# A change to a kernel

A Trainium2 kernel in Tile. Each change is traced through the code before it is run; then its result is given, and at the end why.

## The inputs

From the reference program:

~~~python
D_MODEL = 1024
BATCH = 1
SEQ = 256
DEPTH = 1
EPS = 1e-6
CONV_WIDTH = D_MODEL
CONV_K = 3
GDN_HEADS = 8
GDN_DK = 128
GDN_DV = 128
GDN_CONV_K = 4
GDN_CHUNK = 64
GDN_QK = GDN_HEADS * GDN_DK
GDN_VW = GDN_HEADS * GDN_DV
D_FF = 256 * ((8 * D_MODEL // 3 + 255) // 256)
FFN_CONV_K = 3
IN_SPLITS = (CONV_WIDTH, CONV_WIDTH, CONV_WIDTH, GDN_QK, GDN_QK, GDN_VW, GDN_VW, GDN_HEADS, GDN_HEADS, D_MODEL, D_MODEL)
IN_WIDTH = sum(IN_SPLITS)
N_HEADS_A = 8
HEAD_DIM_A = 64
ROPE_DIM_A = HEAD_DIM_A // 4
NOPE_DIM_A = HEAD_DIM_A - ROPE_DIM_A
KV_RANK = 128
IDX_HEADS = 8
IDX_DIM = 32
IDX_ROPE_DIM = IDX_DIM // 4
TOPK_MAX = 256
N_HEADS_B = 8
HEAD_DIM_B = 64
WIDTH_A = N_HEADS_A * HEAD_DIM_A
WIDTH_B = N_HEADS_B * HEAD_DIM_B
MIX_WIDTH = WIDTH_A + WIDTH_B
Q_BLOCK = 128
ROPE_THETA = 500000.0
PEER_HEADS = 8
N_KEYS = 128
N_EXPERTS = N_KEYS * N_KEYS
PEER_KEY_DIM = 128
PEER_TOPK = 16
PEER_CHUNK = 128
IN_COLS = sum(IN_SIZES)
_drawn_inputs = setup_inputs
def setup_inputs(seed=0):
    out = dict(first_inputs(seed))
    for name, value in second_inputs(seed + 1).items():
        if name != "x":
            out[name + "_2"] = value
    return out
def setup_inputs(seed=0):
    import zlib
    import numpy as np
    out = dict(_drawn_inputs(seed))
    spreads = {}
    factors = {'gdn_norm_g': 5.913,
     'norm_ffn_g': 3.335,
     'g_mix_2': 2.732,
     'g_kv_2': 7.882,
     'g_out_a_2': 8.0,
     'g_out_b_2': 8.0,
     'g_ffn_2': 5.813}
    for name, (base, spread) in spreads.items():
        noise = np.random.default_rng([zlib.crc32(name.encode()), seed]).standard_normal(out[name].shape)
        drawn = base * np.exp(spread * noise) if base else spread * noise
        out[name] = jnp.asarray(drawn.astype(out[name].dtype))
    for name, factor in factors.items():
        out[name] = (out[name] * factor).astype(out[name].dtype)
    return out
~~~

## The kernel

This version passes the check below. Parts that the changes do not touch are left out, as marked.

~~~python
import math
from contextlib import ExitStack
import concourse.bass as bass
import concourse.tile as tile
from concourse import mybir
from concourse._compat import with_exitstack
F32 = mybir.dt.float32
F32R = mybir.dt.float32r
F16 = mybir.dt.float16
I32 = mybir.dt.int32
U32 = mybir.dt.uint32
AF = mybir.ActivationFunctionType
OP = mybir.AluOpType
AX = mybir.AxisListType
PSUM = bass.MemoryType.PSUM
P = 128
S = 256
# ... lines 18 to 30 left out
CC = {"ident": (0, 128), "iota": (128, 128), "tri": (256, 128), "lvl": (384, 384), "cneg": (768, 512),
# ... lines 32 to 116 left out
    def add(self, gen, wait=0):
# ... lines 118 to 137 left out
    def add(self, gen, wait=0, rank=0):
# ... lines 139 to 147 left out
def tile_kernel(ctx: ExitStack, tc: tile.TileContext, a, out, dump=None):
# ... lines 149 to 197 left out
    nc.gpsimd.dma_start(cst, a["consts"][:, :256])
# ... lines 199 to 203 left out
    nc.gpsimd.dma_start(tri, a["consts"][:, CC["tri"][0]:CC["tri"][0] + P])
    ident, iota = (cst[:, CC[k][0]:CC[k][0] + 128] for k in ("ident", "iota"))
# ... lines 206 to 231 left out
    PIECES = (slice(0, 512), slice(512, 768), slice(768, 1024))
# ... lines 233 to 263 left out
    def gemm_a(act, o):
# ... lines 265 to 267 left out
        for kt in range(KT):
            if kt and kt % 2 == 0:
                W.mid()
            c = slice(kt * P, (kt + 1) * P)
            mm3(o, hi[:, c], lo[:, c], ah[:, kt, :], al[:, kt, :], kt == 0, kt == KT - 1)
    def gemm_a2(act, outs):
        parts = [W.get(), W.get()]
        ah, al = act
        for q in range(4):
            if q:
                W.mid()
            for o, (hi, lo) in zip(outs, parts):
                for kt in (2 * q, 2 * q + 1):
                    c = slice(kt * P, (kt + 1) * P)
                    mm3(o, hi[:, c], lo[:, c], ah[:, kt, :], al[:, kt, :], kt == 0, kt == KT - 1)
    def gemm_b(act, outs, k0, first, last, n=512):
        hi, lo = W.get()
        ah, al = act
        for kk in range(2):
            for t in range(2):
                if kk or t:
                    W.mid()
                ts = slice(t * P, (t + 1) * P)
                c = slice(kk * n, (kk + 1) * n)
# ... lines 292 to 310 left out
    def rows2(act, o, k0, t, first, last, n=512, c0=0):
        ts, c1 = slice(t * P, (t + 1) * P), c0 + o.shape[-1]
        return [(o, [a_[:, k0 + kk, ts] for a_ in act], slice(kk * n + c0, kk * n + c1), first and kk == 0, last and kk == 1)
                for kk in range(2)]
    def scaled(pool, x, r, name):
        xn = pool.tile([P, D], F32, name=name, tag="xn", bufs=2)
        for q in range(2):
            c, d = slice(q * 256, (q + 1) * 256), slice(512 + q * 256, 768 + q * 256)
# ... lines 319 to 321 left out
    def norm_fm(xn, pool, ps, tag, bufs, A, B, name, after=None, first=False, order=(0, 1)):
        pts = [ps.tile([P, 2, S], F32, tag=tag, bufs=bufs, name=f"{name}T{q}") for q in range(4)] if ps else tag
        for t, q in [(t, q) for t in order for q in range(4)] if not first else [(t, q) for q in range(4) for t in range(2)]:
            for kk in range(2):
                kt = 2 * q + kk
                nc.tensor.transpose(pts[q][:, kk, t * P:(t + 1) * P], xn[t][:, kt * P:(kt + 1) * P], ident)
        for q, pt in enumerate(pts):
            ks = slice(2 * q, 2 * q + 2)
# ... lines 330 to 333 left out
                for kk in range(2):
                    kt = 2 * q + kk
                    nc.vector.scalar_tensor_tensor(hl[:, kt], pt[:, kk], A[:, kt:kt + 1], hh[:, kt].bitcast(F32),
                                                   op0=OP.mult, op1=OP.subtract)
            else:
                f = pool.tile([P, 2, S], F32, tag="fmtmp", bufs=2, name=f"{name}f{q}")
                for kk in range(2):
                    kt = 2 * q + kk
                    if q % 2:
                        nc.scalar.activation(f[:, kk], pt[:, kk], AF.Identity, scale=A[:, kt:kt + 1], bias=B[:, kt:kt + 1])
                    else:
                        nc.vector.tensor_scalar(f[:, kk], pt[:, kk], A[:, kt:kt + 1], B[:, kt:kt + 1], op0=OP.mult, op1=OP.add)
                split_from(hh[:, ks], hl[:, ks], f)
            if after:
                after(q)
    def ada(chunks, bufs, acc, bank, pace, lag):
        todo = [(n, kt) for n in chunks for kt in range(8)]
        def load(i):
            if i < len(todo):
                n, kt = todo[i]
                nc.sync.dma_start(bufs[i % len(bufs)], a["w_ada"][n, kt])
        for i in range(len(bufs)):
            load(i)
        yield ADAL
        for i, (n, kt) in enumerate(todo):
            src = bufs[i % len(bufs)]
            if kt == 0:
                nc.vector.tensor_scalar(acc, src, cact[:, 0:1], None, op0=OP.mult)
            else:
                nc.vector.scalar_tensor_tensor(acc, src, cact[:, kt:kt + 1], acc, op0=OP.mult, op1=OP.add)
            if kt == 7 and n in (2, 5):
                nc.sync.dma_start(src[0:1], a["b_ada"][:, n * D:(n + 1) * D])
                yield 2 * lag
                nc.vector.tensor_add(acc[0:1], acc[0:1], src[0:1])
            load(i + len(bufs))
            yield pace if kt < 7 else pace + 4
            if kt < 7:
                continue
            if n in (2, 5):
                for q in range(2):
                    c = slice(q * 512, (q + 1) * 512)
                    pg = yield from bank(None)
                    nc.tensor.matmul(pg, ones, acc[:, c], start=True, stop=True)
                    yield lag
                    nc.scalar.activation(acc[:, c], pg, AF.Copy)
                    yield from bank(pg)
                    yield 2
                nc.gpsimd.dma_start(gdr[n // 3], acc)
                yield lag
            else:
                k = (0, 1, None, 2, 3)[n]
                m = mods[:, k * 8:k * 8 + 8]
                pm = yield from bank(None)
                for kk in range(8):
                    nc.tensor.matmul(pm[:, kk:kk + 1], acc[:, kk * P:(kk + 1) * P], ones[:, 0:1], start=True, stop=True)
                yield lag
                nc.vector.tensor_add(m, pm[:, 0:8], pc("bada", 8 * k, 8))
                yield from bank(pm)
                if k % 2:
                    nc.vector.scalar_tensor_tensor(m, m, 1.0, pc("gmix2" if k == 1 else "gffn2"), op0=OP.add, op1=OP.mult)
    with ExitStack() as b1:
        with ExitStack() as s1:
            ps = s1.enter_context(tc.tile_pool(name="psA", bufs=1, reuse_waits="tile", space=PSUM))
            warm = ps.tile([P, P], F32, tag="g", bufs=4, name="warm")
            keep_warm(warm, WARM)
            with tc.tile_pool(name="n1", bufs=1, reuse_waits="tile") as n1:
                jk = [n1.tile([P, D], F32, name=f"jk{t}") for t in range(2)]
                ss = n1.tile([P, 2], F32, name="ss")
                nc.scalar.activation(jk[0], xt[0], AF.Square, accum_out=ss[:, 0:1])
                nc.vector.scalar_tensor_tensor(jk[1], xt[1], 1.0, xt[1], op0=OP.mult, op1=OP.mult, accum_out=ss[:, 1:2])
                r = rsqrt_col(ss, 2, 1.0 / D, EPS, "h")
                W.start(-1)
                W.split()
                xn = [scaled(n1, xt[t], r[:, t:t + 1], f"h{t}") for t in range(2)]
                W.low()
                norm_fm(xn, n1, ps, "g", 4, pc("gmix1"), None, "h", lambda q: W.start(1 + q // 2) if q % 2 else None, True)
            op = b1.enter_context(tc.tile_pool(name="op", bufs=1, reuse_waits="tile"))
            yah = op.tile([P, KT, S], F32R, name="yah")
            yal = op.tile([P, KT, S], F32R, name="yal")
            ya = op.tile([P, KT, S], F32, name="ya")
# ... lines 414 to 421 stand in the diff
            vtm = gp.tile([P, 8, 2, P], F32, name="vtm")
            otm = vtm
            kd = gp.tile([P, 8, P], F32, name="kd")
            zs = gp.tile([P, 2, 8, P], F32, name="zs")
            ssq = gq.tile([P, 2, 2, 8], F32, name="ssq")
            def conv_fm(dst, src, wcols, K):
                nc.scalar.activation(dst, src, AF.Copy, scale=wcols[:, K - 1:K])
                for j in range(K - 2, -1, -1):
                    sh = K - 1 - j
                    nc.vector.scalar_tensor_tensor(dst[:, sh:], src[:, :S - sh], wcols[:, j:j + 1], dst[:, sh:],
                                                   op0=OP.mult, op1=OP.add)
            gcw = pc("gconv").rearrange("p (b k) -> p b k", k=4)
            def q1(pb, h, i):
                cv = gp.tile([P, S], F32, tag="cv", bufs=3, name=f"cv{h}_{i}")
                conv_fm(cv, pb, gcw[:, i * 8 + h, :], 4)
                W.later(1, q2, cv, h, i)
            def q2(cv, h, i):
                if i < 2:
                    dst = kq[:, h, :, 1 - i, :]
                else:
                    dst = gp.tile([P, 2, P], F32, tag="vf", bufs=3, name=f"vf{h}")
                nc.scalar.activation(dst, cv.rearrange("p (c t) -> p c t", c=2), AF.Silu)
                W.later(QLAG, q3, dst, h, i)
            def q3(src, h, i):
                pt = ps.tile([P, 2, P], F32, tag="s", bufs=4, name=f"pqt{h}_{i}")
                for c in range(2):
                    nc.tensor.transpose(pt[:, c, :], src[:, c, :], ident)
                W.later(1, q4, pt, h, i)
            def q4(pt, h, i):
                if i == 2:
                    nc.scalar.activation(vtm[:, h], pt, AF.Copy)
                    done["v"] += 1
                    if done["v"] == 8:
                        room[0] += 2
                    return
                for c in range(2):
                    junk = gp.tile([P, P], F32, tag="junk", bufs=2, name=f"jq{h}{i}{c}")
                    nc.scalar.activation(junk, pt[:, c], AF.Square, accum_out=ssq[:, i, c, h:h + 1])
                done["qk"] += 1
                if i == 1:
                    nc.scalar.activation(kd[:, h], pt[:, 0], AF.Copy)
            def z1(pz, n):
                for t in range(2):
                    zv = zs[:, t, 4 * n:4 * n + 4]
                    nc.scalar.activation(zv, pz[t].rearrange("p (h d) -> p h d", h=4), AF.Silu)
            abh = gq.tile([P, 8, 16], F32R, name="abh")
            abl = gq.tile([P, 8, 16], F32R, name="abl")
            sol, done = {}, {"qk": 0, "L": 0, "v": 0, "S": 0}
            room = [2]
            bg = Background(2)
            def bank(nm, n=4):
                assert room[0] >= 0
                return ps.tile([P, n, P], F32, tag="s", bufs=4, name=nm)
            def gate_columns():
                split_from(abh.rearrange("p a b -> p (a b)"), abl.rearrange("p a b -> p (a b)"), pc("wab"))
                yield 8
                pab = bank("pab").rearrange("p a b -> p (a b)")
                for kt in range(KT):
                    mm3(pab[:16, :S], abh[:, kt, :], abl[:, kt, :], hh[:, kt, :], hl[:, kt, :], kt == 0, kt == KT - 1)
                yield 4
                abT = gq.tile([16, S], F32, name="abT")
                nc.scalar.activation(abT, pab[:16, :S], AF.Copy)
                yield 4
                pt = bank("pabT")
                for t in range(2):
                    nc.tensor.transpose(pt[:, 0, t * 16:t * 16 + 16], abT[:, t * P:(t + 1) * P], ident[:16, :16])
                ptv = pt[:, 0, 0:32].rearrange("p (t x) -> p t x", t=2)
                yield 4
                beta = gq.tile([P, 2, 8], F32, name="beta")
                cs = gq.tile([P, 8], F32, name="cs")
                ae = gq.tile([P, 2, 8], F32, name="ae")
                sp = gq.tile([P, 2, 8], F32, name="sp")
                ea = gq.tile([P, 8], F32, name="ea")
                nc.vector.tensor_add(ae, ptv[:, :, 0:8], dtb[:, None, :].to_broadcast([P, 2, 8]))
                yield 4
                nc.scalar.activation(sp, ae, AF.Abs)
                nc.scalar.activation(beta, ptv[:, :, 8:16], AF.Exp, scale=-1.0)
                nc.scalar.activation(cs, pc("c"), AF.Exp, scale=-1.0)
                nc.scalar.activation(sp, sp, AF.Exp, scale=-1.0)
                nc.scalar.activation(ea, alog, AF.Exp)
# ... lines 502 to 509 left out
                gt = gq.tile([P, 2, 8], F32, name="gt")
                nc.vector.scalar_tensor_tensor(gt, sp, -1.0, ea[:, None, :].to_broadcast([P, 2, 8]),
# ... lines 512 to 518 left out
                gc = gq.tile([P, 2, 2, 8], F32, name="gc")
                nc.vector.tensor_copy(gc.rearrange("p a c h -> p (a c h)"), pgc[:, 0, 0:32])
                gcum, gtot = gc[:, 0], gc[:, 1]
                eg = gq.tile([P, 8], F32, name="eg")
                dk0 = gq.tile([P, 8], F32, name="dk0")
                nc.vector.tensor_sub(dk0, gtot[:, 0], gcum[:, 0])
                sol.update(beta=beta, eg=eg, dk0=dk0)
                for g in range(4):
# ... lines 527 to 530 left out
                    for c in range(2):
                        for i in range(2):
                            h = 2 * g + i
                            nc.tensor.matmul(pr[:, 2 * c + i], gt[:, c, h:h + 1].to_broadcast([P, P]), tri, start=True, stop=True)
                    yield 4
                    E = Ls[:, 4 * g:4 * g + 4]
                    for c in range(2):
                        nc.vector.tensor_tensor(E[:, 2 * c:2 * c + 2], pr[:, 2 * c:2 * c + 2],
                                                gcum[:, c, 2 * g:2 * g + 2, None].to_broadcast([P, 2, P]), op=OP.subtract)
# ... lines 540 to 554 left out
            def scores(g):
# ... lines 556 to 562 left out
                for c in range(2):
                    for i in range(2):
                        h = 2 * g + i
                        nc.tensor.matmul(pk[c][:, i], kq[:, h, c, 0, :], kq[:, h, c], start=True, stop=True)
                done["S"] += 1
                bkk = gq.tile([P, 2, 2], F32, tag="bkk", bufs=2, name=f"bkk{g}")
                nc.vector.tensor_scalar(bkk, ssq[:, 1, :, 2 * g:2 * g + 2], EPS, None, op0=OP.add)
                nc.vector.reciprocal(bkk, bkk)
                nc.vector.tensor_mul(bkk, bkk, sol["beta"][:, :, 2 * g:2 * g + 2])
                yield 3
                AT = gp.tile([P, 4, P], F32, tag="AT", bufs=4, name=f"AT{g}")
                ATs[g] = AT
                for c in range(2):
                    nc.vector.tensor_mul(AT[:, 2 * c:2 * c + 2], pk[c][:, :, 1, :], E[:, 2 * c:2 * c + 2])
                for c in range(2):
                    for i in range(2):
                        nc.vector.scalar_tensor_tensor(E[:, 2 * c + i], pk[c][:, i, 0, :], bkk[:, c, i:i + 1],
                                                       E[:, 2 * c + i], op0=OP.mult, op1=OP.mult)
                room[0] += 2
                yield 3
                nc.vector.tensor_mul(AT, AT, tri[:, None, :].to_broadcast([P, 4, P]))
                done["L"] += 1
            def norms():
                nc.vector.tensor_scalar(ssq, ssq, EPS, None, op0=OP.add)
                nc.scalar.activation(ssq, ssq, AF.Sqrt)
                yield 2
                rr = gq.tile([P, 2, 2, 8], F32, name="rr")
                nc.vector.reciprocal(rr, ssq)
                rq, rk = gq.tile([P, 2, 8], F32, name="rq"), rr[:, 1]
                bk = gq.tile([P, 2, 8], F32, name="bk")
                nbe = gq.tile([P, 8], F32, name="nbe")
                qe = gq.tile([P, 8], F32, name="qe")
                beta, eg = sol["beta"], sol["eg"]
                yield 1
                nc.vector.tensor_scalar(rq, rr[:, 0], 128.0 ** -0.5, None, op0=OP.mult)
                nc.vector.tensor_mul(bk, beta, rk)
                nc.vector.tensor_mul(qe, rq[:, 1], eg)
                nc.vector.tensor_mul(nbe, bk[:, 1], rk[:, 1])
                nc.vector.scalar_tensor_tensor(nbe, nbe, -1.0, eg, op0=OP.mult, op1=OP.mult)
                sol.update(rq=rq, bk=bk, nbe=nbe, qe=qe)
            a16 = gq.tile([P, 256], F32, name="a16")
            nc.gpsimd.dma_start(a16, a["consts"][:, CC["eye16"][0]:CC["eye16"][0] + 256])
            def solve():
                while done["L"] < 4:
                    yield 1
                bg.add(norms(), 6)
                yield XLAG
                d1 = dram.tile([16, P, 16], F32, name="ld1")
                d2 = dram.tile([16, P, 16], F32, name="ld2")
                for b in range(8):
                    r = slice(16 * b, 16 * b + 16)
                    nc.sync.dma_start(d1[:, r].rearrange("s p j -> p s j"), Ls[r, :, r])
                lb = gp.tile([P, 16, 16], F32, name="lb")
                nc.gpsimd.dma_start(lb.rearrange("p i j -> p (i j)"), d1.rearrange("s (b i) j -> (s b) (i j)", i=16))
                tb = gp.tile([P, 16, 16], F32, name="tb")
                nc.scalar.activation(tb.rearrange("p i j -> p (i j)"), a16, AF.Copy)
                yield 10
                for i in range(1, 16):
                    pr_ = gp.tile([P, 16, 16], F32, tag="tpr", bufs=1, name=f"tp{i}")
                    nc.vector.tensor_tensor(pr_[:, :i, :i], tb[:, 0:i, 0:i], lb[:, i, 0:i, None].to_broadcast([P, i, i]), op=OP.mult)
                    nc.vector.tensor_reduce(tb[:, i, 0:i], pr_[:, :i, :i].rearrange("p j k -> p k j"), axis=AX.X, op=OP.add,
                                            negate=True)
                    yield SOLVE[i // 4]
                nc.gpsimd.dma_start(d2.rearrange("s (b i) j -> (s b) (i j)", i=16), tb.rearrange("p i j -> p (i j)"))
                yield XLAG
                for b in range(8):
                    r = slice(16 * b, 16 * b + 16)
                    nc.sync.dma_start(Xs[r, :, r], d2[:, r].rearrange("s p j -> p s j"))
                yield 6
                for g in range(4):
                    bg.add(gdn(g), GSTEP * g)
            def gdn(g):
                hs = (2 * g, 2 * g + 1)
                sy = [(c, h) for c in range(2) for h in hs]
                L, AT, X = Ls[:, 4 * g:4 * g + 4], ATs[g], Xs[:, 4 * g:4 * g + 4]
                dk0 = sol["dk0"]
                def sb(nm, tag):
                    return gp.tile([P, 4, P], F32, tag=f"{tag}{g}", name=f"{nm}_{g}")
                def put(n=1):
                    while room[0] < n:
# ... lines 643 to 649 stand in the diff
                for i in range(4):
                    nc.tensor.transpose(py[:, i], X[:, i], ident)
                yield LAG
                Y = sb("Y", "Y")
                nc.scalar.activation(Y, py, AF.Copy)
# ... lines 655 to 688 stand in the diff
                        while done["v"] < 2 * g + 2 or "bk" not in sol:
                            yield 1
                        bk, rq, nbe, qe = (sol[n] for n in ("bk", "rq", "nbe", "qe"))
                        vb = sb("vb", "V")
                        for i, (c, h) in enumerate(sy):
                            nc.scalar.activation(vb[:, i], vtm[:, h, c], AF.Copy, scale=bk[:, c, h:h + 1])
                        for h in hs:
                            nc.scalar.activation(kd[:, h], kd[:, h], AF.Copy, scale=dk0[:, h:h + 1])
                yield from put()
                pu = bank(f"pu{g}", 2)
                for i in range(2):
                    nc.tensor.matmul(pu[:, i], Y[:, i], vb[:, i], start=True, stop=True)
                yield LAG
                U = X
                nc.scalar.activation(U[:, 0:2], pu, AF.Copy)
                room[0] += 1
                yield LAE
                yield from put()
                pS = bank(f"pS{g}")
                for i, h in enumerate(hs):
                    nc.tensor.matmul(pS[:, i], kd[:, h], U[:, i], start=True, stop=True)
                for i, h in enumerate(hs):
                    nc.tensor.matmul(pS[:, 2 + i], AT[:, i], U[:, i], start=True, stop=True)
                yield LAG
                St = gp.tile([P, 2, P], F32, tag="St", bufs=2, name=f"St{g}")
                nc.scalar.activation(St, pS[:, 0:2], AF.Copy)
                for i, h in enumerate(hs):
                    nc.scalar.activation(otm[:, h, 0], pS[:, 2 + i], AF.Copy, scale=rq[:, 0, h:h + 1])
                room[0] += 1
                yield LAE
                yield from put()
                pq = bank(f"pq{g}")
                for i, h in enumerate(hs):
                    nc.tensor.matmul(pq[:, i], kq[:, h, 1, 0, :], St[:, i], start=True, stop=True)
                for i, h in enumerate(hs):
                    nc.tensor.matmul(pq[:, 2 + i], kq[:, h, 1, 1, :], St[:, i], start=True, stop=True)
                yield LAG
                for i, h in enumerate(hs):
                    nc.vector.scalar_tensor_tensor(vb[:, 2 + i], pq[:, i], nbe[:, h:h + 1], vb[:, 2 + i],
                                                   op0=OP.mult, op1=OP.add)
                for i, h in enumerate(hs):
                    nc.scalar.activation(otm[:, h, 1], pq[:, 2 + i], AF.Copy, scale=qe[:, h:h + 1])
                room[0] += 1
                yield LAE
                yield from put()
                pu2 = bank(f"pv{g}", 2)
                for i in range(2):
                    nc.tensor.matmul(pu2[:, i], Y[:, 2 + i], vb[:, 2 + i], start=True, stop=True)
                yield LAG
                nc.scalar.activation(U[:, 2:4], pu2, AF.Copy)
                room[0] += 1
                yield LAE
                yield from put()
                po = bank(f"po{g}", 2)
                for i in range(2):
                    nc.tensor.matmul(po[:, i], AT[:, 2 + i], U[:, 2 + i], start=True, stop=True)
                yield LAG
                for i, h in enumerate(hs):
                    nc.vector.scalar_tensor_tensor(otm[:, h, 1], po[:, i], rq[:, 1, h:h + 1], otm[:, h, 1],
                                                   op0=OP.mult, op1=OP.add)
                room[0] += 1
                yield 2
                sso = gq.tile([P, 4], F32, tag="sso", bufs=2, name=f"sso{g}")
                for i, (c, h) in enumerate(sy):
                    junk = gp.tile([P, P], F32, tag="junk", bufs=2, name=f"jo{g}{i}")
                    nc.scalar.activation(junk, otm[:, h, c], AF.Square, accum_out=sso[:, i:i + 1])
                yield 2
                ro = rsqrt_col(sso, 4, 1.0 / P, EPS, f"ro{g}")
                yield 2
                for i, (c, h) in enumerate(sy):
                    nc.vector.scalar_tensor_tensor(otm[:, h, c], otm[:, h, c], ro[:, i:i + 1], zs[:, c, h],
                                                   op0=OP.mult, op1=OP.mult)
                yield LAE
                while "ya" not in done:
                    yield 1
                yield from put()
                pt = bank(f"pot{g}")
                for i in range(2):
                    for c in range(2):
                        nc.tensor.transpose(pt[:, 2 * i + c], otm[:, hs[i], c], ident)
# ... lines 769 to 815 left out
            def e1(pb, jj):
                sl = slice(2 * jj, 2 * jj + 2)
# ... lines 818 to 820 left out
            for n, j in ORDER:
# ... lines 822 to 826 left out
                elif n == "z":
                    nz, q = divmod(j, 4)
                    if q == 0:
                        pz = [bank_g(f"pz{nz}{t}", 512) for t in range(2)]
                    gemm_b(H, pz, 2 * q, q == 0, q == 3)
                    if q == 3:
                        W.later(1, z1, pz, nz)
# ... lines 834 to 857 left out
            def m1(pb, jj):
                sl = slice(2 * jj, 2 * jj + 2)
                nc.vector.tensor_mul(gb[:, sl], gb[:, sl], pb)
                W.later(1, m2, jj)
            def m2(jj):
                sl = slice(2 * jj, 2 * jj + 2)
# ... lines 864 to 877 left out
            pz = [[ps.tile([P, 512], F32, tag="g", bufs=4, name=f"pwo{n}{t}") for t in range(2)] for n in range(2)]
# ... lines 879 to 886 left out
            def end_o(p):
                if p == 0:
                    add_o(0, 2, pz[1][0], slice(512, 1024))
# ... lines 890 to 900 left out
            for q in range(4):
                gemm_b((mxh, mxl), pz[0], 2 * q, q == 0, q == 3)
            W.later(1, lambda: [add_o(t, 0, pz[0][t]) for t in range(2)] + [ssp[0].early(1)])
            gemm_b((mxh, mxl), pz[1], 0, True, (False, True))
            W.later(1, lambda: nc.vector.tensor_add(xt[1][:, 512:], xt[1][:, 512:], pz[1][1]))
            gemm_p(3, [lambda i: rows2((mxh, mxl), pz[1][0], 2 * i + 2, 0, False, i == 2)] +
# ... lines 907 to 912 left out
        with ExitStack() as s2:
            ps = s2.enter_context(tc.tile_pool(name="psF", bufs=1, reuse_waits="tile", space=PSUM))
# ... lines 915 to 978 left out
            for j in range(22):
# ... lines 980 to 988 left out
                for i in range(j - 3, j - 2) if 3 <= j < 20 else (17, 18) if j == 21 else ():
                    hi, lo = W.get()
                    uh, ul = uu.pop(i)
                    for t in range(2):
                        ts = slice(t * P, (t + 1) * P)
                        for n in range(2):
                            if t or n:
                                W.mid()
                            c = slice(n * 512, (n + 1) * 512)
# ... lines 998 to 1013 left out
            def y_trans(t):
                pts = []
                for q in range(2):
                    pt = ps.tile([P, 4, P], F32, tag="pu", bufs=4, name=f"yT{t}{q}")
                    for kk in range(4):
                        kt = 4 * q + kk
                        nc.tensor.transpose(pt[:, kk], wf[t][:, kt * P:(kt + 1) * P], ident)
# ... lines 1021 to 1034 left out
            def y_out(t, fs):
                for q, f in enumerate(fs):
                    sl = (slice(None), slice(4 * q, 4 * q + 4), slice(t * P, (t + 1) * P))
# ... lines 1038 to 1043 left out
            def end_f(p):
                half = slice(512, 1024)
# ... lines 1046 to 1070 left out
            gemm_p(3, [lambda i: [(pd[0][n], [u[:, :P] for u in uu[19 + i]], slice(n * 512, (n + 1) * 512), False, i == 2)
# ... lines 1072 to 1089 left out
    with ExitStack() as b2:
        ps = b2.enter_context(tc.tile_pool(name="psB", bufs=1, reuse_waits="tile", space=PSUM))
# ... lines 1092 to 1097 left out
        px = [pbank(f"px{t}") for t in range(2)]
        sbanks = [ps.tile([P, 512], F32, name=f"sb{i}") for i in range(4)]
# ... lines 1100 to 1112 left out
        nc.gpsimd.dma_start(cneg.rearrange("p a b -> p (a b)"), a["consts"][:, CC["cneg"][0]:CC["cneg"][0] + 512])
# ... lines 1114 to 1119 left out
        X = ap.tile([P, 2, 448], F32, name="X")
# ... lines 1121 to 1151 left out
        def index():
            yield from need(X=1, tables=1)
            ci, si = cn[:, :, 0:8:2], sn[:, :, 0:8:2]
            iq = X[:, :, 144:400].rearrange("p t (h d) -> p t h d", h=8)
            nc.scalar.activation(ik4[:, :, 0, 8:32], X[:, :, 408:432], AF.Copy)
            rope(ik4[:, :, 0, 0:4], ik4[:, :, 0, 4:8], X[:, :, 400:404], X[:, :, 404:408], ci, si, [P, 2, 4], "ik")
# ... lines 1158 to 1160 left out
            nc.vector.tensor_copy(ik4[:, :, 1:4, :], ik4[:, :, 0:1, :].to_broadcast([P, 2, 3, 32]))
            rope(iqr[:, :, :, 0:4], iqr[:, :, :, 4:8], iq[:, :, :, 0:4], iq[:, :, :, 4:8],
                 ci[:, :, None, :].to_broadcast([P, 2, 8, 4]), si[:, :, None, :].to_broadcast([P, 2, 8, 4]), [P, 2, 8, 4], "iq")
            nc.vector.tensor_scalar(iw, X[:, :, 432:440], 8.0 ** -0.5, None, op0=OP.mult)
            yield "PE"
            ptk = yield from sbank()
            for t in range(2):
                nc.tensor.transpose(ptk[:, t * P:(t + 1) * P], ik4[:, t].rearrange("p a b -> p (a b)"), ident)
            ptq = yield from sbank()
            for g in range(2):
                for t in range(2):
                    nc.tensor.transpose(ptq[:, g * S + t * P:g * S + (t + 1) * P],
                                        iqr[:, t, 4 * g:4 * g + 4, :].rearrange("p a b -> p (a b)"), ident)
# ... lines 1174 to 1179 left out
        def chosen(t):
            nk = (t + 1) * P
            rls = {}
            for h2 in range(4):
                pb2 = yield from sbank()
                pd2 = pb2.rearrange("p (a b) -> p a b", a=2)[:, :, :nk]
                r = slice(32 * h2, 32 * h2 + 32)
# ... lines 1187 to 1211 left out
        def latent():
            yield from need(X=1, tables=1)
            yield
            ss = ap.tile([P, 2], F32, name="lss")
            for t in range(2):
                nc.scalar.activation(latn[:, t], X[:, t, 0:128], AF.Square, accum_out=ss[:, t:t + 1])
# ... lines 1218 to 1220 left out
            for t in range(2):
                nc.scalar.activation(latn[:, t], X[:, t, 0:128], AF.Copy, scale=r[:, t:t + 1])
            rope(krp[:, :, 0, 48:56], krp[:, :, 0, 56:64], X[:, :, 128:136], X[:, :, 136:144], cn, sn, [P, 2, 8], "kr")
# ... lines 1224 to 1226 left out
            for t in range(2):
                nc.tensor.transpose(ptl[:, t * P:(t + 1) * P], latn[:, t], ident)
# ... lines 1229 to 1232 left out
            for j2 in range(2):
                pt = yield from sbank()
                for i in range(2):
                    j = 2 * j2 + i
                    c = slice(i * S, (i + 1) * S)
                    nc.tensor.matmul(pt[:, c], wuk[:, 2 * j:2 * j + 2, :].rearrange("p a b -> p (a b)"), latT, start=True, stop=False)
                    for t in range(2):
                        nc.tensor.matmul(pt[:, i * S + t * P:i * S + (t + 1) * P], krp[:, t].rearrange("p a b -> p (a b)"),
                                         ident, start=False, stop=(t == 1))
# ... lines 1242 to 1250 left out
        def forget():
            fl = ap.tile([P, 2, 8], F32, name="fl")
            ft = ap.tile([P, 2, 8], F32, name="ft")
            yield from need(X=1)
            nc.vector.tensor_add(fl, X[:, :, 440:448], bfg[:, None, :].to_broadcast([P, 2, 8]))
# ... lines 1256 to 1273 left out
        def queries():
# ... lines 1275 to 1277 left out
            rope(qr[:, :, :, 48:56], qr[:, :, :, 56:64], qa[:, :, :, 0:8], qa[:, :, :, 8:16],
                 cn[:, :, None, :].to_broadcast([P, 2, 8, 8]), sn[:, :, None, :].to_broadcast([P, 2, 8, 8]), [P, 2, 8, 8], "qr")
            yield "PE"
            for j2 in range(2):
                pt = yield from sbank()
                for i in range(2):
                    for t in range(2):
                        j = 2 * j2 + i
                        nc.tensor.transpose(pt[:, i * S + t * P:i * S + (t + 1) * P],
                                            qr[:, t, 2 * j:2 * j + 2, :].rearrange("p a b -> p (a b)"), ident)
# ... lines 1288 to 1297 left out
        def unit(b, t, heads):
# ... lines 1299 to 1306 left out
            for i, h in enumerate(heads):
                r = slice(64 * (h % 2), 64 * (h % 2) + 64)
# ... lines 1309 to 1311 left out
                if b == 1:
                    f0 = fm8[:, 0, h:h + 1].to_broadcast([P, P])
                    nc.tensor.matmul(o[:, :P], f0, tri, start=False, stop=(t == 0))
                    if t == 1:
                        nc.tensor.matmul(o[:, P:S], f0, ones, start=False, stop=False)
                        nc.tensor.matmul(o[:, P:S], fm8[:, 1, h:h + 1].to_broadcast([P, P]), tri, start=False, stop=True)
            yield 3
            if b == 0:
                nc.vector.tensor_tensor(lg, pl, addm[t][:, None, :nk].to_broadcast([P, m, nk]), op=OP.add)
# ... lines 1321 to 1326 left out
            nc.vector.tensor_reduce(mx[:, :m], lg, axis=AX.X, op=OP.max, negate=True)
# ... lines 1328 to 1335 left out
            for i in range(m):
                for s in range(n):
                    c = (i * n + s) * P
                    nc.tensor.transpose(pt[:, c:c + P], lg[:, i, s * P:(s + 1) * P], ident)
# ... lines 1340 to 1358 left out
        def mixed(b, t):
            ri = ap.tile([P, 8], F32, tag="ri", bufs=4, name=f"ri{b}{t}")
            nc.vector.reciprocal(ri, rsum[:, b, t])
            nc.vector.tensor_mul(oo[b][:, t].rearrange("p (h d) -> p h d", h=8),
                                 po_[b, t].rearrange("p (h d) -> p h d", h=8), ri[:, :, None].to_broadcast([P, 8, 64]))
# ... lines 1364 to 1374 left out
            for j in range(4):
                nc.tensor.transpose(pt[:, j], jk_[:, j * P:(j + 1) * P], ident)
            yield
            sl = (slice(None), slice(4 * b, 4 * b + 4), slice(t * P, (t + 1) * P))
# ... lines 1379 to 1402 left out
        pxs = [px[t][:, :448] for t in range(2)]
        for q in range(2):
            gemm_p(2, [lambda i, t=t: rows2(H, pxs[t], 4 * q + 2 * i, t, q == i == 0, q == i == 1, 448) for t in range(2)])
        def ex():
            for t in range(2):
                nc.scalar.activation(X[:, t], px[t][:, :448], AF.Copy)
            tell("X")
# ... lines 1410 to 1447 left out
            g = ap.tile([P, 512], F32, tag="of", bufs=2, name=f"gw{t}")[:, :c.stop - c.start]
# ... lines 1449 to 1460 left out
        pz = [[pbank(f"pwo{t}") for t in range(2)]]
        for q in range(2):
            gemm_b(H, pz[0], 2 * q, q == 0, False)
        until("O1", 2)
        pz.append(take(2))
        for q in range(2):
            gemm_b(H, pz[1], 2 * q, q == 0, (q == 1, False))
        W.later(1, lambda: res(pz[1][0], slice(512, 1024), 0))
# ... lines 1469 to 1473 left out
        def rest(i, n, t, c0=None):
            if n != i // 2:
                return []
            if c0 is None:
                return rows2(H, pz[n][t], 4 + 2 * (i % 2), t, False, i % 2 == 1)
            return rows2(H, ends[c0 // 256] if ends else pz[n][t][:, :S], 4 + 2 * (i % 2), t, i % 2 == 0, i % 2 == 1, 512, c0)
        def end_w(p):
            if p == 0:
                res_sq(1, 0, pz[0][1])
            if p == 1:
                ssp[1].early(1)
                res_sq(1, 2, pz[1][1], slice(512, 1024))
# ... lines 1486 to 1488 left out
            if p == 2:
                res_sq(0, 0, pz[0][0])
# ... lines 1491 to 1512 left out
    with ExitStack() as b3:
# ... lines 1514 to 1516 left out
        with ExitStack() as s4:
            rp = s4.enter_context(tc.tile_pool(name="rp", bufs=1, reuse_waits="tile"))
            ps = s4.enter_context(tc.tile_pool(name="psU", bufs=1, reuse_waits="tile", space=PSUM))
# ... lines 1520 to 1526 left out
            nc.scalar.activation(iota4, iota[:, :, None].to_broadcast([P, P, 4]), AF.Copy)
# ... lines 1528 to 1535 left out
            def router():
                keys = pc("keys")
                V = nc.vector
                ci, sh = (scratch(c, 1).rearrange("p (t h k) -> p t h k", t=2, h=8).bitcast(U32) for c in (126, 127))
                for h in range(8):
# ... lines 1541 to 1544 left out
                    for s in range(2):
                        r = slice(64 * s, 64 * s + 64)
# ... lines 1547 to 1556 left out
                    for r in range(2):
                        k = slice(8 * r, 8 * r + 8)
# ... lines 1559 to 1570 left out
                    for c0, a0, na, nb in ((0, 0, 1, 16), (16, 1, 3, 8), (40, 4, 4, 4), (56, 8, 8, 1)):
                        V.tensor_tensor(cand[:, :, c0:c0 + na * nb].rearrange("p t (a b) -> p t a b", a=na),
                                        vv[:, :, 0, a0:a0 + na, None].to_broadcast([P, 2, na, nb]),
                                        vv[:, :, 1, None, 0:nb].to_broadcast([P, 2, na, nb]), op=OP.add)
                    yield 600
                    for r in range(2):
                        k = slice(8 * r, 8 * r + 8)
                        for t in range(2):
                            V.max(bs[:, t, h, k], cand[:, t])
                        for t in range(2):
                            V.max_index(ci[:, t, h, k], bs[:, t, h, k], cand[:, t])
# ... lines 1582 to 1586 left out
                V.tensor_sub(ge, bs, bs[:, :, :, 0:1].to_broadcast([P, 2, 8, 16]))
                V.tensor_copy(cif, ci)
                V.tensor_scalar(sh, ci, 3, None, op0=OP.logical_shift_right)
# ... lines 1590 to 1593 left out
                V.tensor_scalar(sh, ci, 2, None, op0=OP.logical_shift_right)
# ... lines 1595 to 1603 left out
                V.tensor_reduce(sm, ge, axis=AX.X, op=OP.add)
# ... lines 1605 to 1608 left out
                V.tensor_mul(ge, ge, ri[:, :, :, None].to_broadcast([P, 2, 8, 16]))
                yield 1500
                for t in range(2):
                    nc.scalar.activation(idx[:, t], iif[:, t, :, :, 0:1].to_broadcast([P, 2, 8, 16]), AF.Copy)
                for j in range(1, 16):
# ... lines 1614 to 1616 left out
                    for t in range(2):
                        mk = scratch(120 + 2 * t + j % 2, 1).rearrange("p (s h k) -> p s h k", s=2, h=8).bitcast(U32)
                        V.copy_predicated(idx[:, t], mk, iif[:, t, :, :, j:j + 1].to_broadcast([P, 2, 8, 16]))
                    yield 1080
                pls = []
                for t in range(2):
                    pl = ps.tile([P, 3, P], F32, tag="s", bufs=5, name=f"psl{t}")
                    for k, s_ in enumerate((idx[:, t, 0], idx[:, t, 1], ge[:, t])):
                        nc.tensor.transpose(pl[:, k], s_.rearrange("p h k -> p (h k)"), ident)
                    pls.append(pl)
                yield 0
                for t in range(2):
                    c = slice(t * P, (t + 1) * P)
# ... lines 1630 to 1635 left out
                for step in range(66):
                    pay()
                    if step < 64:
                        ts = slice(4 * step, 4 * step + 4)
                        ab = rp.tile([P, 2, P, 4], F16, tag="ab", bufs=2, name=f"ab{step}")
                        gg = rp.tile([P, 2, P, 4], F16, tag="gg", bufs=2, name=f"gg{step}")
                        nc.vector.tensor_tensor(ab, iota4[:, None].to_broadcast([P, 2, P, 4]),
                                                i16[:, :, None, ts].to_broadcast([P, 2, P, 4]), op=OP.is_equal)
                        nc.vector.tensor_tensor(gg, ab[:, 0:1].to_broadcast([P, 2, P, 4]),
                                                g16[:, :, None, ts].to_broadcast([P, 2, P, 4]), op=OP.mult)
# ... lines 1646 to 1655 left out
                    if 0 <= step - 2 < 64:
                        tg = step - 2
                        c0 = progress[0]
                        ts = slice(4 * tg, 4 * tg + 4)
# ... lines 1660 to 1713 left out
        with ExitStack() as s5:
# ... lines 1715 to 1740 left out
            def v_part(o, c, w, part, t, cols, first=False):
                (wh, wl), (hi, lo) = w, part
                ts = slice(t * P, (t + 1) * P)
                mm3(o, wh[:, ts], wl[:, ts], hi[:, cols], lo[:, cols], c == 0 or first, c == 127 or (c == 123 and o is pa[1][1]))
            ws = [wsplit(0)]
            for c in range(124):
# ... lines 1747 to 1749 left out
                for t in range(2):
                    for n in range(2):
                        v_part(pa[t][n], c, w, part, t, slice(n * 512, (n + 1) * 512))
# ... lines 1753 to 1763 left out
            def finish(t):
                for n in range(2):
                    for e, c in enumerate((slice(n * 256, n * 256 + 256), slice(n * 256 + 512, n * 256 + 768))):
# ... lines 1767 to 1770 left out
                for n in range(2):
                    c = slice(n * 512, (n + 1) * 512)
                    nc.sync.dma_start(out[t * P:(t + 1) * P, c], zo[t][:, c])
            add_x(1, slice(512, 1024), pa[1][1])
            halves = (slice(0, 512), slice(512, 1024))
# ... lines 1776 to 1812 left out
def _consts():
    import numpy as np
    i = np.arange(P)
    ident = (i[:, None] == i[None, :])
# ... lines 1817 to 1820 left out
        same = (i[:, None] >> (l + 1)) == (i[None, :] >> (l + 1))
# ... lines 1822 to 1825 left out
    return np.ascontiguousarray(np.concatenate([ident, iota, tri] + lv + cneg + [eye], axis=1).astype(np.float32))
def _layout(inp):
    import numpy as np
    C = np.ascontiguousarray
    def col(w):
        k, n = w.shape
        return C(w.reshape(k // P, P, n // P, P).transpose(2, 1, 0, 3).reshape(n // P, P, k))
    def tok(w, n):
        k, m = w.shape
        return C(w.reshape(k // (2 * P), 2, P, m // n, n).transpose(3, 0, 2, 1, 4).reshape(-1, P, 2 * n))
# ... lines 1836 to 1842 left out
    o = {"x": C(A["x"][0])}
# ... lines 1844 to 1850 left out
    o["w_down"] = C(A["w_down"][0].reshape(22, P, D))
    o["w_ada"] = C(A["w_ada_2"][0].reshape(8, P, 6, 1024).transpose(2, 0, 1, 3))
    o["b_ada"] = C(A["b_ada_2"].reshape(1, 6144))
# ... lines 1854 to 1861 left out
    o["peer_u"] = C(A["peer_u_2"][0].reshape(P, P, KT, P).transpose(0, 3, 2, 1).reshape(P, P, D))
    o["peer_v"] = C(A["peer_v_2"][0].reshape(P, P, D))
    o["w_uv"] = C(A["w_uv_2"][0].reshape(P, 512))
    o["w_uk"] = C(A["w_uk_2"][0])
    keys = np.concatenate([A["peer_keys1_2"][0].T, A["peer_keys2_2"][0].T], axis=0)
    wab = A["w_in"][0][:, 7168:7184].reshape(8, P, 16).transpose(1, 0, 2).reshape(P, 128)
    o["params"] = C(np.concatenate([
# ... lines 1869 to 1872 left out
    o["consts"] = _consts()
    for nm, k in (("A_log", "gdn_A_log"), ("dt_bias", "gdn_dt_bias"),
                  ("norm_final_g", "norm_final_g"), ("b_forget", "b_forget_2"), ("g_final", "g_final_2"),
                  ("goa", "g_out_a_2"), ("gob", "g_out_b_2")):
        o[nm] = C(A[k].reshape(-1))
    o["pos"] = C(A["positions_2"].reshape(-1))
# ... lines 1879 to 1894 left out
~~~

## The check

Each version is built for the chip and then run in the instruction-level simulator with its race detector on. The run must end, and the outputs must be finite and agree with the reference within bounds. A version can fail by a data race, a semaphore race, a deadlock, NaN or inf, wrong values, a read of memory that it has not written, or a refusal by the build. The simulator fills memory that was never written with NaN and refuses most reads of bytes that still belong to an earlier tile. Tile gives a tile its slot at its first write; tiles of one tag take their slots in the order in which the code first writes them, while other ready work may be reordered; a deadlock over slots is found when the kernel is built.

## Change 1, to the kernel above

~~~diff
--- before.py
+++ after.py
@@ -414,8 +414,8 @@
             sg_ = ExitStack()
             gp = sg_.enter_context(tc.tile_pool(name="gp", bufs=1, reuse_waits="tile"))
             gq = sg_.enter_context(tc.tile_pool(name="gq", bufs=1, reuse_waits="tile"))
-            lvl = gq.tile([P, 3, P], F32, name="lvl")
-            nc.gpsimd.dma_start(lvl.rearrange("p a b -> p (a b)"), a["consts"][:, CC["lvl"][0]:CC["lvl"][0] + 384])
+            lvl = gq.tile([P, P], F32, name="lvl")
+            nc.gpsimd.dma_start(lvl, a["consts"][:, CC["lvl"][0]:CC["lvl"][0] + P])
             alog = bcast_row(gq, a["A_log"], 8, "alog")
             dtb = bcast_row(gq, a["dt_bias"], 8, "dtb")
             kq = gp.tile([P, 8, 2, 2, P], F32, name="kq")
@@ -643,7 +643,7 @@
                         yield 1
                     room[0] -= n
                 C = sb("C", "CW")
-                nc.vector.tensor_mul(C, L, lvl[:, 0, None, :].to_broadcast([P, 4, P]))
+                nc.vector.tensor_mul(C, L, lvl[:, None, :].to_broadcast([P, 4, P]))
                 yield GFIRST
                 yield from put()
                 py = bank(f"py{g}")
@@ -655,34 +655,41 @@
                 room[0] += 1
                 yield LAE
                 for l in range(3):
-                    ci, co = (slice(0, P), slice(0, P)) if l < 2 else (slice(64, P), slice(0, 64))
+                    full = slice(0, P)
+                    pairs = [(full, full)] if l == 0 else [(slice(32 * l * q, 32 * l * (q + 1)), slice(32 * l * (q + 1), 32 * l * (q + 2)))
+                                                           for q in ((0, 2) if l == 1 else (0,))]
                     yield from put()
                     pw = bank(f"pw{g}{l}")
                     for i in range(4):
-                        nc.tensor.matmul(pw[co, i], (C if l < 2 else L)[ci, i, co], Y[ci, i], start=True, stop=True)
+                        for e, o in pairs:
+                            nc.tensor.matmul(pw[e, i, o], (L if l else C)[o, i, e], Y[o, i, o], start=True, stop=True)
                     yield LAG
                     Wt = sb("Wt", "CW")
-                    nc.scalar.activation(Wt[co], pw[co], AF.Copy)
+                    for e, o in pairs:
+                        nc.scalar.activation(Wt[e, :, o], pw[e, :, o], AF.Copy)
                     room[0] += 1
                     yield LAE
                     yield from put()
                     pz = bank(f"pz{g}{l}")
                     for i in range(4):
-                        nc.tensor.matmul(pz[:, i], X[co, i], Wt[co, i], start=True, stop=True)
+                        for e, o in pairs:
+                            nc.tensor.matmul(pz[e, i, o], X[e, i, e], Wt[e, i, o], start=True, stop=True)
                     yield LAG
-                    nc.vector.tensor_sub(Y, Y, pz)
                     if l == 0:
-                        C = sb("C", "CW")
-                        nc.vector.tensor_mul(C, L, lvl[:, 1, None, :].to_broadcast([P, 4, P]))
+                        nc.vector.tensor_sub(Y, Y, pz)
+                    for e, o in pairs if l else ():
+                        nc.vector.tensor_scalar(Y[e, :, o], pz[e, :, o], -1.0, None, op0=OP.mult)
                     room[0] += 1
                     yield LAE
                     if l < 2:
                         yield from put()
                         px = bank(f"px{g}{l}")
                         for i in range(4):
-                            nc.tensor.transpose(px[:, i], Y[:, i], ident)
+                            for e, o in pairs:
+                                nc.tensor.transpose(px[:32 * l or P, i, e], Y[e, i, o], ident[e, e])
                         yield LAG
-                        nc.scalar.activation(X, px, AF.Copy)
+                        for e, o in pairs:
+                            nc.scalar.activation(X[o, :, e], px[:32 * l or P, :, e], AF.Copy)
                         room[0] += 1
                         yield LAE
                     if l == 1:
~~~

### Trace

1. The hunks in order.
 - Hunk 1: `lvl` in pool `gq` shrinks from `[P, 3, P]` to `[P, P]`, and its DMA takes 128 columns of `a["consts"]` instead of 384.
 - Hunk 2: the mask operand of `C` becomes `lvl[:, None, :]`.
 - Hunk 3, `pairs`: block lists per level.
 - Hunk 3, `pw`/`Wt`: only the `[e, i, o]` blocks are computed and copied; the left factor is `L` for l = 1, 2.
 - Hunk 3, `pz`/`Y`: only `[e, i, o]` blocks; a subtract at l = 0, a negated copy later. The second `C` disappears.
 - Hunk 3, `px`/`X`: transposes of the `Y` blocks land on partitions `:32 * l or P`; copies go to `X[o, :, e]`.

2. Does the smaller `lvl` hold the right mask? `_consts` concatenates `[ident, iota, tri] + lv + ...`, so column 384 begins `lv[0]`, agreeing with `"lvl": (384, 384)`. The old `lvl[:, 0]` was those same 128 columns. The tile and DMA shapes are both [128, 128]. `lvl[:, None, :].to_broadcast([P, 4, P])` has the old shape. The growth is negative, so space closes.

3. `pairs` by hand.
 - l = 0: `[(0:128, 0:128)]`.
 - l = 1, q = 0: e = 0:32, o = 32:64. q = 2: e = 64:96, o = 96:128.
 - l = 2, q = 0: e = 0:64, o = 64:128.
 These are the lower off-diagonal blocks `[o, e]` of the 64- and 128-wide merges. All indices stay within 128.

4. Is the algebra preserved? `Y` starts as the transpose of `X`. At l = 0, `pw` = CᵀY, `pz` = XᵀCᵀY and `Y` loses it, as before; `px` transposes all of `Y` into all of `X`. At l = 1, block [e, o] of XᵀCᵀY is X[e,e]ᵀ · L[o,e]ᵀ · Y[o,o], because X and Y are block diagonal with 32-wide blocks. The code has `L[o, i, e]` and `Y[o, i, o]`, giving [e, o], then `X[e, i, e]` as lhsT. It matches. No mask is needed, since the slice takes exactly the lower block; at l = 2 that is the block that the previous form also took from unmasked `L` (`L[64:128, i, 0:64]`). `Y[e, o]` was zero before, so the negated product equals the subtraction.

5. Are the l = 2 inputs current? `Y[64:128, i, 64:128]` needs block [64:96, 96:128], written at l = 1 by `tensor_scalar`. `X[0:64, i, 0:64]` needs [32:64, 0:32], written by `X[o, :, e]` with o = 32:64, e = 0:32. Both are under the names read. `X` above the diagonal remains zero from the earlier full copy. After l = 2 only `Y` is read; `U = X` is overwritten before its reads. The values close.

6. Does anything read unwritten bytes? At l = 1, `Wt` is written at `[e, :, o]` and read at `Wt[e, i, o]`, the same blocks. `pw`, `pz` and `px` are likewise read only where written: `px[:32, :, 0:32]` and `px[:32, :, 64:96]`. This closes.

7. Slots: `C` and `Wt` share tag `CW{g}`. The order is now C, Wt0, Wt1, Wt2. Wt0 follows C's last reader, the `pw` matmuls of l = 0, whose results Wt0 itself copies. Wt1 follows Wt0's last read in `pz` at l = 0. No cycle appears. The `room` decrements and increments per bank are unchanged.

8. Operand legality: matmul contraction ranges start at 32, 96, 0, 64, and both operands agree (`L[o]`/`Y[o]`, `X[e]`/`Wt[e]`, `Y[e]`/`ident[e, e]`). Outputs start at 0 or 64. The Trainium skill on TensorE takes the tile position from those starts at 0/32/64/96. Each output is 32 to 128 columns, inside one bank. The ACT copy reads partitions 0:32 and writes 32:64 or 96:128, starting at quadrants. `tensor_scalar` has one PSUM input and writes SBUF. Nothing is illegal.

9. Do PE writes now meet in a bank? At l = 1, the `pw` writes alternate between row tile 32 into partitions 0:32 and row tile 96 into 64:96. The `pz` writes alternate between row tile 0 into 0:32 and row tile 64 into 64:96. Each pair shares a bank but not a quadrant. The skill's PSUM page quotes AWS that different row tiles cannot access the same bank at once, while its own measured TensorE collision is for one bank × quadrant. These two are doubtful rather than certain.

10. The `px` transposes at l = 1, per i:
 - q = 0: `px[:32, i, 0:32]` from `Y[0:32, i, 32:64]`, row tile 0, column tile 0.
 - q = 2: `px[:32, i, 64:96]` from `Y[64:96, i, 96:128]`, row tile 64, column tile 0.
 Both land on partitions 0:32 of the one bank `px{g}1` (4 × 128 × 4 = 2048 bytes), and they alternate over i = 0..3: eight back-to-back transposes with row tiles 0, 64, 0, 64, and so on. Are they ordered? They are all on TensorE, so queue order alone stands between them; no `yield` or wait lies inside the two loops. The skill states that matmuls in different row groups run concurrently, starting about 4 ns apart, and that two TensorE writes from different row tiles of one tiling mode into one bank × quadrant raise `PSUM_COLLISION` at 4 or more fp32 columns. Here there are 32 columns. Bank tracking orders different engines, while two TensorE instructions keep only queue order, which does not suffice across row tiles. Disjoint columns do not help, because the rule is by bank × quadrant.

11. Does an earlier level hide this? The old code wrote every bank from one row tile: the full array at l < 2, then row 64 alone for `pw` and row 0 alone for `pz` at l = 2. In the new l = 2 there is one pair, so one row tile per bank. The hazard is new and limited to l = 1, in all four `gdn(g)`.

12. Weighing: values, slots, legality and initialisation close. The standing fault is step 10, two row tiles writing one bank and quadrant unordered in `px`; `pw` and `pz` at l = 1 are weaker cases of the same kind and issue earlier. The forecast is a PSUM bank conflict at l = 1; if the detector ignores row-tile concurrency, the version passes.

Verdict before the run: it fails with a data race (chance of passing: 40 in 100).

### Result

The version failed with a data race.

~~~text
PsumBankConflict: PSUM bank conflict (core 0): PE WRITE(px01_2735) and the earlier PE WRITE(px01_2735) both use PSUM bank 6, partitions 0-31, and nothing orders them: the earlier instruction is PE instruction #1567 and engine PE is only synchronized with PE instructions through #1510. PSUM collision: two Tensor Engine matmuls from different row tiles (stationary operands at SBUF partitions 0 and 64, tiling mode 32x128) write the same PSUM bank quadrant (partitions 0-31 and 0-31) without ordering. The PE array runs different row tiles of one tiling mode concurrently; on trn2 this is NRT error 1004 (PSUM_COLLISION) at 4 or more fp32 columns per matmul and silently wrong sums at 1-2 columns.
Prior Instruction I-2736 :  PE Matmult wait:S[DVE_49]>=283 out=[dt.float32@px01_2735_set:[[512, 32], [1, 32]]] in=[dt.float32@cst_81_set:[[256, 32], [1, 32]], dt.float32@Y_0_2291_set+32:[[512, 32], [1, 32]]] start_tensor_calc=True stop_tensor_calc=True is_transpose=True tile_size=(32, 32) tile_position=(0, 0) 
Current Instruction I-2737 :  PE Matmult out=[dt.float32@px01_2735_set+64:[[512, 32], [1, 32]]] in=[dt.float32@cst_81_set+16448:[[256, 32], [1, 32]], dt.float32@Y_0_2291_set+32864:[[512, 32], [1, 32]]] start_tensor_calc=True stop_tensor_calc=True is_transpose=True tile_size=(32, 32) tile_position=(64, 0) 
~~~

## Trying a fix

Step 10 found this: instructions I-2736 and I-2737 are its first two `px01` transposes, row tiles 0 and 64, both into bank 6, partitions 0-31. A repair must separate their quadrants; landing each block on its destination partitions `o` does so and keeps the transposes blockwise.

~~~diff
--- before.py
+++ after.py
@@ -687,8 +687,8 @@
                         for i in range(4):
                             for e, o in pairs:
-                                nc.tensor.transpose(px[:32 * l or P, i, e], Y[e, i, o], ident[e, e])
+                                nc.tensor.transpose(px[o, i, e], Y[e, i, o], ident[e, e])
                         yield LAG
                         for e, o in pairs:
-                            nc.scalar.activation(X[o, :, e], px[:32 * l or P, :, e], AF.Copy)
+                            nc.scalar.activation(X[o, :, e], px[o, :, e], AF.Copy)
                         room[0] += 1
                         yield LAE
~~~

At l = 1 row tile 0 writes only partitions 32-63 and row tile 64 only 96-127, so no quadrant is shared. The copies read exactly those blocks; l = 0 is unchanged. The `pw` and `pz` matmuls of that level already share a bank across different quadrants and drew no message before `px01`. Bank and `room` counts stay. The new risks are an output starting at partition 96 and a later fault at l = 2; both look small. Chance of passing: 88 in 100.

The patched version was refused by the build.

~~~text
DOES NOT COMPILE: (Matmult: I-2736)Source Kernel "kernel:"File "kernel.py",line 689 [INTERNAL_ERROR] [NCC_IBIR151] PSUM partition on transpose matrix multiplication outputs must be 0, got partition 32 instead!
[cut]
~~~

### A second try, on top of the first

The first try had the cause right, but its patch fell short: the build refused it before any simulator result. The message, cut after its second frame, says that a transpose's PSUM output must start at partition 0 and that I-2736 starts at 32. That is the patched `px[o, i, e]` at l = 1, where the first pair has o = 32:64. Two blockwise transposes therefore have to start at partition 0, and their inputs at partitions 0 and 64 bring the row-tile collision back. The repair needs one row tile and a start at 0. One transpose of all of `Y[:, i]` per `i` gives both, and leaves each block's transpose at `px[o, i, e]`, where the narrow copies read it. Only the blockwise transpose is undone; the blockwise products and copies stay.

~~~diff
--- before.py
+++ after.py
@@ -686,6 +686,5 @@
                         px = bank(f"px{g}{l}")
                         for i in range(4):
-                            for e, o in pairs:
-                                nc.tensor.transpose(px[o, i, e], Y[e, i, o], ident[e, e])
+                            nc.tensor.transpose(px[:, i], Y[:, i], ident)
                         yield LAG
                         for e, o in pairs:
~~~

The line is the one that the passing kernel had, so the build accepts its shape, and four full-array transposes into one bank leave no second row tile. `Y` is wholly written since its first copy. The copies still take only `[o, :, e]`. What could remain is a fault behind `px01`, in the l = 2 matmuls or in a later `gdn(g)`; those use one row tile per bank at l = 2, and `pw` and `pz` at l = 1 use separate quadrants. Chance of passing: 91 in 100.

The patched version passed the check.

The run confirms that one full-array transpose per `i` builds and clears the conflict in `px`; the patched version was not run on a chip. The patch cures the fault and gives up only the blockwise transposes at l = 1. The first try's "must separate their quadrants" is false: one row tile is enough. The second try's "The repair needs one row tile" is too strong as well, and inputs at partitions 0 and 64 bring the collision back only within one bank: by the rule in the first message, two blockwise transposes that both start at partition 0 but write separate banks would not meet (not run). `pw` and `pz` at l = 1 still write one bank from two row tiles in different quadrants, which the check accepts.

## Why change 1 failed

The deciding rule stands in the first message and on the Trainium skill's PSUM page: two TensorE writes from different row tiles of one tiling mode into one bank and quadrant collide, disjoint columns or not, and queue order does not separate them. Before the change `nc.tensor.transpose(px[:, i], Y[:, i], ident)` used the full array, so one row tile wrote the bank.

A second rule, from the build, limits the repair: the PSUM output of a float32 transpose, as here, must start at partition 0.

A chip would be harmed too: by that page, error 1004 at 4 or more fp32 columns, and 32 are written here.

The trace in hindsight. The forecast was right, with the right cause. Step 10 decided it and holds. The doubt in step 9 is settled for the simulator: `pw` and `pz` at l = 1, whose row tiles write one bank in different quadrants (0:32 and 64:96), issue earlier and were not flagged, and the patched version keeps them. For a chip the doubt remains, since AWS's quoted rule speaks of the bank and the measured TensorE collision of bank and quadrant (not run). Step 12's closing "if the detector ignores row-tile concurrency" is answered: it does not.

To carry over. When full-array TensorE operations are cut into partition blocks, list each one's row tile (SBUF start partition) and the bank and quadrant it writes; two different row tiles of one tiling mode in one bank and quadrant need an order beyond the queue, or can be brought to one row tile, to separate banks or, for matmuls, to separate quadrants, which the check accepts.
